# A change to a kernel

A Trainium2 kernel in raw Bass. Each change is traced through the code before it is run; then its result is given, and at the end why.

## The inputs

From the reference program:

~~~python
D_MODEL = 1024
BATCH = 1
SEQ = 1024
DEPTH = 2
DEC_BATCH = 8
DEC_SEQ = 8
PAST_LEN = 4096
PAGE_SIZE = 128
HEAD_DIM = 64
NSA_HEADS = 12
NSA_KV_HEADS = 2
NSA_GROUP = NSA_HEADS // NSA_KV_HEADS
NSA_WIDTH = NSA_HEADS * HEAD_DIM
NSA_KV_WIDTH = NSA_KV_HEADS * HEAD_DIM
CMP_BLOCK = 64
CMP_HIDDEN = 128
SLC_BLOCK = CMP_BLOCK
SLC_TOPN = 16
WINDOW = 512
Q_CHUNK = 64
FORCED_SCORE = 1e4
XATTN_HEADS = 4
XATTN_WIDTH = XATTN_HEADS * HEAD_DIM
N_MEM = 256
POOL_WINDOWS = (2, 4, 8, 16)
POOL_GROUPS = len(POOL_WINDOWS)
POOL_GROUP_DIM = 192
POOL_WIDTH = POOL_GROUPS * POOL_GROUP_DIM
POOL_STATE = max(POOL_WINDOWS) - 1
MIX_WIDTH = NSA_WIDTH + XATTN_WIDTH
NSA_IN_WIDTH = NSA_WIDTH + 6 * NSA_KV_WIDTH + 3 * NSA_HEADS + XATTN_WIDTH
POOL_IN_WIDTH = POOL_WIDTH + XATTN_WIDTH
D_FF = 2816
CONV_WIDTH = 3
REL_BUCKETS = 32
REL_MAX_DIST = 128
N_NSA_LAYERS = (DEPTH + 1) // 2
N_POOL_LAYERS = DEPTH // 2
EPS = 1e-6
NEG_INF = -1e30
kernel_name = 'nsa_pool_hybrid_decode_step'
~~~

The reference program's inputs, by name, type and shape:

~~~text
x_prompt: float32 [1, 1024, 1024]
x_sample: float32 [8, 8, 1024]
cache_nsa_kv: float32 [1, 320, 128, 4, 2, 64]
cache_nsa_win: float32 [1, 8, 512, 2, 2, 64]
cache_mem_kv: float32 [2, 8, 256, 2, 4, 64]
state_pool: float32 [1, 8, 15, 768]
state_ffn_conv: float32 [2, 8, 2, 5632]
page_table: int32 [8, 32]
mem_prompt: float32 [1, 256, 1024]
rel_bias: float32 [32, 12]
g_mix: float32 [2, 1024]
g_mem: float32 [2, 1024]
g_ffn: float32 [2, 1024]
w_in_nsa: float32 [1, 1024, 1828]
q_gain_nsa: float32 [1, 64]
k_gain_nsa: float32 [1, 64]
cmp_pos: float32 [1, 2, 64, 64]
cmp_w1: float32 [1, 2, 64, 64, 128]
cmp_b1: float32 [1, 2, 128]
cmp_w2: float32 [1, 2, 128, 64]
cmp_b2: float32 [1, 2, 64]
w_in_pool: float32 [1, 1024, 1024]
w_pool_grp: float32 [1, 4, 192, 192]
pool_scale: float32 [1, 768]
w_mem_kv: float32 [2, 1024, 512]
xq_gain: float32 [2, 64]
xk_gain: float32 [2, 64]
w_out: float32 [2, 1024, 1024]
w_up: float32 [2, 1024, 5632]
conv_w: float32 [2, 3, 5632]
conv_b: float32 [2, 5632]
w_down: float32 [2, 2816, 1024]
~~~

## The kernel

This version passes the check below. Parts that the changes do not touch are left out, as marked.

~~~python
from contextlib import ExitStack
import math
import numpy as np
import concourse.bass as bass
from concourse import mybir
F32 = mybir.dt.float32
F32R = mybir.dt.float32r
I32 = mybir.dt.int32
ALU = mybir.AluOpType
ACT = mybir.ActivationFunctionType
X = mybir.AxisListType.X
P = 128
D_MODEL = 1024
KC = D_MODEL // P
SEQ = 1024
B, L = 8, 8
TS = B * L
TE = SEQ + TS
T = TE + 4
QT = SEQ // P
PAST = 4096
PAGE = 128
PAGES = PAST // PAGE
HD = 64
G, R = 2, 6
H = G * R
# ... lines 27 to 31 left out
NCS = PAST // CB
# ... lines 33 to 37 left out
FC = DFF // P
PG = 192
NPC = 6
POOLW = (2, 4, 8, 16)
# ... lines 42 to 53 left out
TH = TE // 2
HP = TH // 2
KH = KC // 2
# ... lines 57 to 59 left out
PAIRS = (3, 3, 3, 2)
# ... lines 61 to 71 left out
Z_Q, Z_KS, Z_KW, Z_XQ, Z_KC, Z_VC, Z_VS, Z_VW, Z_GATE = 0, 6, 7, 8, 10, 11, 12, 13, 14
NZ = 15
# ... lines 74 to 99 left out
        self.nc, self.ctx, self.ins, self.outs = nc, ctx, ins, outs
# ... lines 101 to 129 left out
def load_pages(k, sp, b, pages, dst, loaded):
    with sp.Fori(0, PAGES // LOOKUP) as i:
        _, found = k.nc.values_load_multi_w_load_instructions(
            k.cst["page_table"][0:1, bass.ds(b * PAGES + i * LOOKUP, LOOKUP)], engines=(mybir.EngineType.SP,),
            min_val=0, max_val=k.n_pages - 1, skip_runtime_bounds_check_because="VectorE clamped the table to the pages that exist")
        for x in range(LOOKUP):
            sp.dma_start(dst[:, bass.ds(i * LOOKUP + x, 1), :].rearrange("p a n -> p (a n)"), pages[found[x]]).then_inc(loaded, 16)
def load_some_pages(k, eng, kind, b, a, e, pages, dst, loaded):
    _, found = k.nc.values_load_multi_w_load_instructions(
        k.cst["page_table"][0:1, b * PAGES + a:b * PAGES + e], engines=(kind,), min_val=0, max_val=k.n_pages - 1,
        skip_runtime_bounds_check_because="VectorE clamped the table to the pages that exist")
    for x in range(a, e):
        eng.dma_start(dst[:, x, :], pages[found[x - a]]).then_inc(loaded, 16)
# ... lines 143 to 155 left out
def load_constants(k, octx, names):
    for n in names:
        k.cst[n] = k.sb(octx, n, CONSTANTS[n])
    with ExitStack() as ctx:
        loaded = k.sem(ctx, "constants_loaded")
        block = ctx.enter_context(k.nc.Block())
        @block.sync
        def _(sp):
            for n in names:
                sp.dma_start(k.cst[n][:], k.ins[n]).then_inc(loaded, 16)
            sp.wait_ge(loaded, 16 * len(names))
# ... lines 167 to 178 left out
def load_near_bias(k, eng, loaded):
    src = bass.AP(k.row_dram.tensor, P - 1, [[H * RW - 1, P], [RW, H], [1, 256]])
    eng.dma_start(k.near_bias, src).then_inc(loaded, 16)
class Scaled:
    def __init__(self, k, ctx, x, out, gain, room, loaded=None):
        self.k, self.x, self.out, self.gain, self.loaded = k, x, out, gain, loaded
# ... lines 185 to 194 left out
    def act(self, act, between=lambda i: None):
        for i in range(KC):
            if self.loaded and i % 2 == 0:
                act.wait_ge(self.loaded[i // 2], 16)
            act.activation(self.out[0][:, i, :], self.x[:, i, :], ACT.Copy, scale=self.gain[:, i:i + 1]).then_inc(self.rounded, 1)
# ... lines 200 to 205 left out
        for done, cols, src, after in ((self.tail_rooted, slice(SEQ, T), self.tail(), self.tail_summed),
                                       (self.rooted, slice(0, SEQ), self.body(), self.summed)):
            act.wait_ge(after, 1)
            act.activation(self.rms[:, cols], src, ACT.Sqrt, bias=self.k.cst["norm_bias"][:, WHOLE:WHOLE + 1],
                           scale=self.k.cst["norm_scale"][:, WHOLE:WHOLE + 1]).then_inc(done, 1)
# ... lines 211 to 214 left out
    def dve(self, dve, between=lambda i: None):
        for i in range(KC):
            dve.wait_ge(self.rounded, i + 1)
            dve.scalar_tensor_tensor(out=self.out[1][:, i, :], in0=self.x[:, i, :], scalar=self.gain[:, i:i + 1],
                                     in1=self.out[0][:, i, :].bitcast(F32), op0=ALU.mult, op1=ALU.subtract).then_inc(self.split, 1)
# ... lines 220 to 247 left out
class Split:
# ... lines 249 to 252 left out
    def act(self, act):
        for rows, i in self.chunks:
            act.activation(self.out[0][0:rows, i, :], self.src[0:rows, i, :], ACT.Copy).then_inc(self.rounded, 1)
    def dve(self, dve):
        for n, (rows, i) in enumerate(self.chunks):
            dve.wait_ge(self.rounded, n + 1)
            dve.tensor_tensor(self.out[1][0:rows, i, :], self.src[0:rows, i, :], self.out[0][0:rows, i, :].bitcast(F32),
                              ALU.subtract).then_inc(self.split, 1)
# ... lines 261 to 264 left out
class Weights:
    def __init__(self, k, ctx, name, cols, over=None):
# ... lines 267 to 272 left out
        self.loaded = [k.sem(ctx, f"{name}_loaded{s}") for s in range(2)]
# ... lines 274 to 282 left out
    def load(self, sp, t, s, src, cols):
        sp.wait_ge(self.split, t + (self.base + 1))
        sp.dma_start(self.whole[:, s, 0:cols], src).then_inc(self.loaded[s], 16)
    def part(self, k, pool, t, j, s, cols):
        whole, high, low = (x[:, s, 0:cols] for x in (self.whole, self.high, self.low))
        pool.wait_ge(self.loaded[s], j * 16 + (self.base // 2 * 16 + 16))
# ... lines 289 to 291 left out
        pool.tensor_tensor(low, whole, high.bitcast(F32), ALU.subtract).then_inc(self.split, 1)
# ... lines 293 to 300 left out
    def multiply(self, pe, t, s, terms, out, ready=None, only=None):
        only = only or range(len(terms))
        if only[0] == 0:
            pe.wait_ge(self.split, t + (self.base + 3))
        for kk in only:
            rows, high, low = terms[kk]
# ... lines 307 to 322 left out
def project(k, name, w, w_src, n, terms, make_tokens, read, following=(), late_load=None, next_w=None, part_following=True, norm=None):
# ... lines 324 to 411 left out
                        dve.wait_ge(norm.squared, m + 1)
                        norm.accumulate(dve, m)
            else:
                pairs(dve, n, take)
    w.finish_stage(n, () if next_w else following)
    if next_w:
        next_w.finish_stage(0, following)
def page_rows(spare):
    row_len = 2 * L2 * G * 2
    return spare[:, :, :].rearrange("p a n -> p (a n)")[:, 0:(PAGES + 1) * row_len].rearrange("p (a n) -> p a n", a=PAGES + 1)
def head_roots(spare):
    return spare[:, :, :].rearrange("p b n -> p (b n)")[:, 0:CUT]
def head_cuts():
    return [(slice(HEAD_ROWS * cut, HEAD_ROWS * cut + HEAD_ROWS), cut * CUT, min(CUT, TE - cut * CUT)) for cut in range(CUTS)]
def first_stage(k, ctx, w, x, x_loaded, parts, z, gain, clamped, rows_loaded, head_rstd):
    nc, c = k.nc, k.cst
# ... lines 428 to 495 left out
    def half(h):
# ... lines 497 to 506 left out
    def _(sp):
        src = k.ins["mem"].rearrange("k p t -> p k t")
        for h in range(2):
            sp.dma_start(mem[:, half(h), :], src[:, half(h), :]).then_inc(mem_loaded[h], 16)
            for name in EARLY[3 * h:3 * h + 3]:
                sp.dma_start(c[name][:], k.ins[name]).then_inc(early_loaded, 16)
        for h in range(2):
            sp.dma_start(mem_w[:, half(h), :], k.ins["w_mem"][0][:, half(h), :]).then_inc(w_loaded[h], 16)
# ... lines 515 to 521 left out
        for h in range(2):
            sp.wait_ge(w_split[h], 1)
            sp.dma_start(mem_w[:, half(h), :], k.ins["w_mem"][1][:, half(h), :]).then_inc(w_loaded[2 + h], 16)
# ... lines 525 to 529 left out
        for layer in range(2):
# ... lines 531 to 537 left out
    def _(pool):
        w.start_pool(pool)
        for layer in range(2):
            pool.wait_ge(w_rounded, 2 * layer + 2)
            pool.tensor_tensor(w_low[layer][:, half(1), :], mem_w[:, half(1), :], w_high[layer][:, half(1), :].bitcast(F32),
                               ALU.subtract).then_inc(w_split[1], 1)
# ... lines 544 to 613 left out
    def _(act):
        act.wait_ge(early_loaded, 16 * len(EARLY))
        def squares(h):
            act.wait_ge(mem_loaded[h], 16)
            act.activation(sq[h][:, :, :], mem[:, half(h), :], ACT.Square).then_inc(squared, 1)
        def round_memory(layer, h):
            for i in range(h * HALF, (h + 1) * HALF):
                act.activation(mem_high[layer][:, i, :], mem[:, i, :], ACT.Copy, scale=c["g_mem"][:, layer, i:i + 1]).then_inc(mem_rounded, 1)
        def round_weights(layer, h):
            act.wait_ge(w_loaded[2 * layer + h], 16)
            act.activation(w_high[layer][:, half(h), :], mem_w[:, half(h), :], ACT.Copy).then_inc(w_rounded, 1)
# ... lines 625 to 676 left out
    def _(dve):
        def split_memory(layer, h):
            for i in range(h * HALF, (h + 1) * HALF):
                dve.wait_ge(mem_rounded, layer * KC + i + 1)
                dve.scalar_tensor_tensor(out=mem_low[layer][:, i, :], in0=mem[:, i, :], scalar=c["g_mem"][:, layer, i:i + 1],
                                         in1=mem_high[layer][:, i, :].bitcast(F32), op0=ALU.mult, op1=ALU.subtract).then_inc(mem_split, 1)
        def split_weights(layer):
            dve.wait_ge(w_rounded, 2 * layer + 1)
            dve.tensor_tensor(w_low[layer][:, half(0), :], mem_w[:, half(0), :], w_high[layer][:, half(0), :].bitcast(F32),
                              ALU.subtract).then_inc(w_split[0], 1)
# ... lines 687 to 747 left out
def front(k, z, zs, spare, comp_k, comp_v, w1, gates, rows_loaded):
# ... lines 749 to 757 left out
    with ExitStack() as ctx:
# ... lines 759 to 845 left out
        def _(pe):
# ... lines 847 to 888 left out
            def own_move(x):
                kv, g = x // G, x % G
# ... lines 891 to 933 left out
        def _(dve):
# ... lines 935 to 967 left out
            for b in range(1, B):
# ... lines 969 to 971 left out
                elif 3 <= b < 3 + 2 * G:
                    kv, g = (b - 3) // G, (b - 3) % G
# ... lines 974 to 1000 left out
        def _(act):
            def load_half(b, a=PAGES // 2, e=PAGES):
                load_some_pages(k, act, mybir.EngineType.Activation, b, a, e, k.ins["cmp_pages"], rows[b % 2], rows_loaded[b % 2])
# ... lines 1004 to 1026 left out
def prompt_attention(k, z, gates, area, comp_k, comp_v, mix):
    nc, c = k.nc, k.cst
    WK = WINDOW + P
# ... lines 1030 to 1038 left out
    UN = len(units)
    with ExitStack() as ctx:
# ... lines 1041 to 1100 left out
        def group_list(u):
            t = units[u][1]
            first = 0 if u % 2 == 0 else t - 4
# ... lines 1104 to 1113 left out
        def phase_list(x):
            wl, ws = (QT - x) * P, (x + 1) * P
            first = wl - WK
# ... lines 1117 to 1143 left out
        def bank(f, g):
# ... lines 1145 to 1165 left out
        def _(pe):
# ... lines 1167 to 1210 left out
            def values(a):
# ... lines 1212 to 1215 left out
                first = a == 0 or groups[a - 1][0] != u
# ... lines 1217 to 1241 left out
        def _(dve):
            dve.memset(mx[:], LOWEST)
            dve.memset(whole_lc[:], 0.0)
            dve.tensor_copy(ident_r[:, :], c["ident"][:, :]).then_inc(ident_rounded, 1)
# ... lines 1246 to 1343 left out
        def _(act):
# ... lines 1345 to 1363 left out
            def copy(a):
                act.wait_ge(turned, a + 1)
                n = len(groups[a][1]) * 2 * P
                act.activation(pt[:, a % 4, 0:n], turned_bank(a)[:, 0:n], ACT.Copy).then_inc(copied, 1)
            def place(u):
                i, t = units[u]
                act.wait_ge(valued, u + 1)
                act.activation(mix[:, i, t * P:(t + 1) * P], out(u), ACT.Copy).then_inc(placed, 1)
# ... lines 1372 to 1376 left out
            for p in range(NP):
                count = ends[2 * p + 1] - at
                ahead = [exponentials(u) for u in (2 * p + 3, 2 * p + 4) if u < UN]
                total = STEPS * len(ahead)
                for r in range(count):
# ... lines 1382 to 1386 left out
                    first, end = (total * max(0, y - later) // (count - later) for y in (r, r + 1))
# ... lines 1388 to 1393 left out
BUFFERS = 3
FREED = 8
class Past:
    def __init__(self, k, ctx, spare):
        self.kv = [spare.rearrange("p a n -> p (a n)")[:, 0:PAGES * 2 * P].rearrange("p (a n) -> p a n", a=PAGES)]
        self.kv += [k.sb(ctx, f"past_rows{s}", [P, PAGES, 2 * P])[:, :, :] for s in range(1, 2)]
        self.wk = k.sb(ctx, "window_keys", [P, 2, WINDOW])
        self.wv = k.sb(ctx, "window_values", [P, 2, 4, P])
        self.loaded = [k.sem(ctx, f"past_loaded{s}") for s in range(BUFFERS)]
    def load(self, k, sp, b, win_valued=None, pages_read=None):
        s = b % BUFFERS
        sp.dma_start(self.wk[:, b % 2, :], k.ins["win_k"][b]).then_inc(self.loaded[s], 16)
        if pages_read:
            for piece in range(PAGES // FREED):
                sp.wait_ge(pages_read[piece], b - BUFFERS + 1)
                load_some_pages(k, sp, mybir.EngineType.SP, b, piece * FREED, (piece + 1) * FREED, k.ins["kv_pages"], self.kv[s], self.loaded[s])
        else:
            load_pages(k, sp, b, k.ins["kv_pages"], self.kv[s], self.loaded[s])
        if win_valued:
            sp.wait_ge(win_valued, b - 1)
        sp.dma_start(self.wv[:, b % 2, :, :], k.ins["win_v"][b].rearrange("(a p) n -> p a n", p=P)).then_inc(self.loaded[s], 16)
    def wait_loaded(self, eng, b):
        eng.wait_ge(self.loaded[b % BUFFERS], (b // BUFFERS + 1) * 16 * (PAGES + 2))
def sample_attention(k, octx, zs, comp_k, comp_v, mix, past, spare, past_spare, first, following):
    nc, c = k.nc, k.cst
    WIN = WINDOW + L
    KEYS = PAST + L
    GL = G * L
    PARTS_OF_MAX = 9
    CHUNK = 512
    NS = 1 + PAST // CHUNK
    turn_groups = [[("w", a * P, P, a) for a in range(4)] + [("w", WINDOW, L, 4)]]
    key_tiles = [("s", a * P, P if a < PAGES else L, a) for a in range(PAGES + 1)]
    turn_groups += [key_tiles[a:a + 5] for a in range(0, PAGES + 1, 5)]
# ... lines 1428 to 1430 left out
    with ExitStack() as ctx:
        rows2 = k.sb(ctx, "past_rows2", [P, PAGES, 2 * P])
        past.kv.append(rows2[:, :, :])
        w = Weights(k, octx, "w_out0", KC * P, over=rows2)
        spare = spare.rearrange("p a n -> p (a n)")
# ... lines 1436 to 1495 left out
        pages_read = [k.sem(ctx, f"pages_read{x}") for x in range(PAGES // FREED - 1)] + [valued]
# ... lines 1497 to 1509 left out
        def outputs(b, x):
            return k.ps[0:ROWS, 6 + b % 2, x * P:(x + 1) * P]
        @block.sync
        def _(sp):
            for dst, name in ((sum_heads, "sum_heads"), (spread_heads, "spread_heads")):
                sp.dma_start(dst, k.ins[name]).then_inc(c_loaded, 16)
            for b in range(first, B):
                sp.wait_ge(scored, (b - 2) * NS + 1)
                past.load(k, sp, b, win_valued, pages_read if b >= BUFFERS else None)
            sp.wait_ge(valued, B - 2)
            w.load_next(sp, 0, following)
        @block.tensor
        def _(pe):
            w.start_pe(pe)
            ident = c["ident"]
            for _ in range(20):
                pe.transpose(k.ps[:, 7, 0:P], ident[:, :], ident[:, :])
            pe.wait_ge(queries, 1)
            for b in range(B):
                last = pe.matmul(block_scores()[:, b, :], qd[:, b, :], comp_k[:, b, :], start=True, stop=True)
            last.then_inc(blocks_scored, 1)
            pe.wait_ge(queries, 2)
            for b in range(B):
                pe.matmul(k.ps[0:ROWS, 1, b * 2 * L:(b + 1) * 2 * L], qd[:, b, :], zs[:, Z_KS:Z_KS + 2, of_sample(b)], start=True, stop=True)
# ... lines 1534 to 1558 left out
            def score(b, u):
# ... lines 1560 to 1563 left out
                if u == 0:
                    past.wait_loaded(pe, b)
# ... lines 1566 to 1578 left out
            def values(b, n):
# ... lines 1580 to 1584 left out
                for x, (what, _, w, tile) in enumerate(turn_groups[n]):
                    if what == "w":
                        out, end = outputs(b, 0), 4
                        mv = past.wv[:, b % 2, tile, :] if tile < end else newv[:, b, 1, :]
                    else:
                        out, end = outputs(b, 1), PAGES
                        mv = past.kv[s][:, tile, P:2 * P] if tile < end else newv[:, b, 0, :]
# ... lines 1592 to 1594 left out
                elif n in read_after:
                    last.then_inc(pages_read[read_after[n]], 1)
            def turn_back(b):
                pe.wait_ge(combined, b + 1)
                if b >= 1:
                    pe.wait_ge(placed, b)
                pe.transpose(k.ps[:, 3, 0:ROWS], os_[:, :], ident[0:ROWS, 0:ROWS]).then_inc(back, 1)
            pe.wait_ge(ready, 1)
            for u in range(NS):
                score(0, u)
            for b in range(B):
                def ahead(u):
                    if b + 1 < B:
                        score(b + 1, u)
                turn(b, 0)
                ahead(0)
                ahead(1)
                values(b, 0)
                turn(b, 1)
                ahead(2)
# ... lines 1615 to 1675 left out
        def _(dve):
# ... lines 1677 to 1692 left out
            dve.tensor_tensor(lc[:, :, :], lc[:, :, :], mm[:, :].rearrange("p (b o) -> p b o", o=1).broadcast_to([ROWS, B, NCS]),
                              ALU.subtract).then_inc(blocks_lowered, 1)
# ... lines 1695 to 1734 left out
            def take(b, u):
                at = b * NS + u
                bank = k.ps[0:ROWS, at % 3, :]
# ... lines 1738 to 1779 left out
            for b in range(B):
                def ahead(u):
# ... lines 1782 to 1784 left out
                ahead(0)
                ahead(1)
                if b:
                    combine(b - 1)
                ahead(2)
                for n in range(2, NG):
                    if n % 2 == 0:
                        copy(dve, b, n)
                    if n == 6 and b:
                        place(b - 1)
                    ahead(n + 1)
            combine(B - 1)
            place(B - 1)
    w.finish_stage(0, following)
    return w
def memory_attention(k, layer, xq, mix_out, past=None, ahead=0, reload=None):
    nc, c = k.nc, k.cst
    NB4 = 4
    STEPS = QT + B // NB4
    with ExitStack() as ctx:
        keys = k.sb(ctx, "sample_mem_keys", [P, B, 2, NMEM])
        vals = k.sb(ctx, "sample_mem_values", [P, B, 2, 2 * P])
        qd = k.sb(ctx, "mem_queries_diagonal", [P, 2, B, XH, L])
# ... lines 1808 to 1815 left out
        loaded = k.sem(ctx, "mem_rows_loaded")
# ... lines 1817 to 1827 left out
        stored = k.sem(ctx, "mem_mixed")
        reloaded = k.sem(ctx, "tokens_reloaded")
        block = ctx.enter_context(nc.Block())
        @block.sync
        def _(sp):
            sp.dma_start(keys[:], k.ins["cmem_k"][layer].rearrange("b p n -> p b n").rearrange("p b (c n) -> p b c n", c=2)).then_inc(loaded, 16)
            sp.dma_start(vals[:], k.ins["cmem_v"][layer].rearrange("b p n -> p b n").rearrange("p b (c n) -> p b c n", c=2)).then_inc(loaded, 16)
            for b in range(ahead):
                past.load(k, sp, b)
            if reload:
                sp.dma_start(reload[0][:], reload[1]).then_inc(reloaded, 16)
                sp.wait_ge(reloaded, 16)
        def score_view(n):
            return k.ps[:, 2 * (n % 2):2 * (n % 2) + 2, :].rearrange("p b n -> p (b n)")
        def head_at(y):
            return 2 * (y % 2) + y // 2
# ... lines 1844 to 1847 left out
        VALUES, BACK = 6, 7
        @block.tensor
        def _(pe):
            def score(n):
# ... lines 1852 to 1862 left out
                else:
                    if n == QT:
                        pe.wait_ge(placed, 1)
                        pe.wait_ge(loaded, 32)
# ... lines 1867 to 1884 left out
            def values(n, x):
# ... lines 1886 to 1897 left out
                else:
                    for xx in range(NB4):
                        b = (n - QT) * NB4 + xx
                        for mt in range(2):
                            last = pe.matmul(k.ps[32 * xx:32 * xx + 32, VALUES, 0:2 * P], pt[:, s, mt * P + 32 * xx:mt * P + 32 * xx + 32],
# ... lines 1903 to 1905 left out
            def turn_back(n):
                pe.wait_ge(normed, n + 1)
                if n >= 1:
                    pe.wait_ge(stored, n)
                for ch in range(2):
                    last = pe.transpose(k.ps[:, BACK, ch * P:(ch + 1) * P].bitcast(F32R), turn_o[:, n % 2, ch * P:(ch + 1) * P], ident_r[:, :])
                last.then_inc(back, 1)
            score(0)
            score(1)
            pe.wait_ge(ident_rounded, 1)
            turn(0, 0)
            turn(0, 1)
            score(2)
            for n in range(STEPS):
                turn(n + 1, 0)
                values(n, 0)
                turn(n + 1, 1)
                if n >= 1:
                    turn_back(n - 1)
                values(n, 1)
                score(n + 3)
            turn_back(STEPS - 1)
        @block.vector
        def _(dve):
            def maximum(n):
                if n >= STEPS:
                    return
                dve.wait_ge(scored, n + 1)
                heads = XH if n < QT else 1
# ... lines 1935 to 1949 left out
            def norm(n):
# ... lines 1951 to 1957 left out
                else:
                    dve.tensor_scalar(o[:, n % 2, :], k.ps[:, VALUES, 0:2 * P], rs[:, n % 4, 0:1], None, ALU.mult).then_inc(normed, 1)
            dve.tensor_copy(ident_r[:, :], c["ident"][:, :]).then_inc(ident_rounded, 1)
# ... lines 1961 to 1975 left out
        def _(act):
# ... lines 1977 to 1999 left out
            def copy_second(n):
# ... lines 2001 to 2005 left out
                act.activation(pt[:, 2 * (n % 2) + 1, :], k.ps[:, 5, :], ACT.Copy).then_inc(second_copied, 1)
# ... lines 2007 to 2015 left out
def pooled_input(k, w, w_src, x, x_saved, mix, xn, following):
# ... lines 2017 to 2026 left out
    with ExitStack() as ctx:
# ... lines 2028 to 2031 left out
        high = k.sb(ctx, "pooled_high", [P, NPC // 2, T], F32R)
        low = k.sb(ctx, "pooled_low", [P, NPC // 2, T], F32R)
        wh = k.sb(ctx, "pool_weights_high", [P, NPC, 3, P], F32R)
        wl = k.sb(ctx, "pool_weights_low", [P, NPC, 3, P], F32R)
        spare = x[:, :, :].rearrange("p a n -> p (a n)")
# ... lines 2037 to 2054 left out
        loaded = k.sem(ctx, "pool_loaded")
# ... lines 2056 to 2082 left out
        def _(sp):
            for name in POOLING:
                sp.dma_start(c[name][:], k.ins[name]).then_inc(loaded, 16)
            sp.dma_start(raw, k.ins["w_grp"]).then_inc(loaded, 16)
            sp.dma_start(pick[:], k.ins["head_pick"][:, 0:2, 0:HR]).then_inc(loaded, 16)
            sp.dma_start(spread_w[:], k.ins["head_spread"][0:HR, 0:2, :]).then_inc(loaded, 16)
# ... lines 2089 to 2099 left out
        def _(pool):
            w.start_pool(pool)
            pool.memset(mix[:, 3, TE:T], 0.0)
            for t in range(w.parted, NTILES):
# ... lines 2104 to 2113 left out
                if t == NTILES - 2:
                    pool.wait_ge(loaded, 16 * (len(POOLING) + 3))
                    pool.tensor_scalar(wh[:], raw, 1.0, None, ALU.mult)
                    pool.drain()
                    pool.tensor_tensor(wl[:], raw, wh[:].bitcast(F32), ALU.subtract).then_inc(weights_split, 1)
# ... lines 2119 to 2179 left out
        def _(dve):
# ... lines 2181 to 2195 left out
            def lower(n):
                ph, pl = parts_of(n)
                dve.wait_ge(rounded, n + 1)
                dve.tensor_tensor(pl, pooled[n], ph.bitcast(F32), ALU.subtract).then_inc(split, 1)
# ... lines 2200 to 2261 left out
        def _(act):
# ... lines 2263 to 2265 left out
            def round_high(n):
                act.wait_ge(done, n + 1)
                act.activation(parts_of(n)[0], pooled[n], ACT.Copy).then_inc(rounded, 1)
            def out(n):
                m = order[n]
                act.wait_ge(multiplied, n + 1)
                act.activation(in_cuts(mix[:, m, :]), cut_set(k, n % 2), ACT.Copy, scale=c["pool_scale"][:, m:m + 1]).then_inc(scaled, 1)
            def square(m, sq):
                act.wait_ge(taken, NPC + m + 1)
                act.activation(sq[:, 0:T], mix[:, NPC + m, :], ACT.Square).then_inc(squared, 1)
# ... lines 2276 to 2279 left out
            for n, ch in enumerate(order):
# ... lines 2281 to 2283 left out
                act.activation(es[:, :, 0:PST], state[:, ch, :].rearrange("p (b n) -> p b n", b=B), ACT.Copy).then_inc(state_placed, 1)
# ... lines 2285 to 2287 left out
                act.activation(tails[:, ch, PST:].rearrange("p (b n) -> p b n", b=B), es[:, :, L:ES], ACT.Copy).then_inc(tailed, 1)
                if 1 <= n <= 3:
                    round_high(n - 1)
            act.wait_ge(loaded, 16 * (len(POOLING) + 3))
# ... lines 2292 to 2307 left out
class FeedForwardSpace:
    def __init__(self, k, ctx, layer, space, x):
        self.k, self.layer, self.x = k, layer, x
# ... lines 2311 to 2351 left out
    def round_first(self, act, w, loaded, blocks):
        for n in blocks:
            act.wait_ge(w.loaded[n % 2], loaded)
            act.activation(self.ring(n, KH * P)[0], self.first_block(w, n), ACT.Copy).then_inc(self.w_rounded, 1)
    def split_first(self, pool, w, loaded, blocks):
        for n in blocks:
            high, low = self.ring(n, KH * P)
            pool.wait_ge(self.w_rounded, n + 1)
            pool.tensor_tensor(low, self.first_block(w, n), high.bitcast(F32), ALU.subtract).then_inc(self.w_split, 1)
# ... lines 2361 to 2376 left out
        return act.activation(self.channel(m), self.tokens(m), ACT.Copy, scale=self.gain[:, m:m + 1])
    def accumulate(self, dve, m):
        dve.drain()
        first = self.channel(0) if m == 1 else self.sum_of_squares
        dve.tensor_tensor(self.sum_of_squares, first, self.channel(m), ALU.add).then_inc(self.accumulated, 1)
# ... lines 2382 to 2388 left out
def feed_forward(k, layer, f, w, x, space, following=(), next_w=None, result=None, saved=None):
# ... lines 2390 to 2396 left out
    with ExitStack() as ctx:
# ... lines 2398 to 2438 left out
        d_rounded = k.sem(ctx, "gated_blocks_rounded")
        d_split = k.sem(ctx, "gated_blocks_split")
# ... lines 2441 to 2469 left out
        def source(q, piece):
            t, half, n = piece // 2, piece % 2, width(q)
# ... lines 2472 to 2511 left out
        def bank(q, which):
# ... lines 2513 to 2532 left out
        def down_block(p, j):
            row = 3 * down_slot(p, j)
            return tuple(t[:, row:row + PAIRS[p], :] for t in (th, tl))
        def wait_block_free(eng, p, j):
# ... lines 2537 to 2541 left out
            elif n < len(DOWN_SLOTS):
                eng.wait_ge(d_split, BLOCKS)
# ... lines 2544 to 2549 left out
        def gated_quadrants(p):
            if p == 0:
                n = PAIRS[0]
                return staged_high[:, 0:n, :], staged_high[:, n:2 * n, :], staged_low[:, 0:n, :], staged_low[:, n:2 * n, :]
            n = PAIRS[p]
            return tuple(staged[:, kk * n:kk * n + n, cols * TH:cols * TH + TH] for kk in range(2) for cols in range(2))
        def gated_raw(p, j):
            d11, d12, d21, d22 = gated_quadrants(p)
            row = 3 * down_slot(p, 2)
            return raw[:, row:row + PAIRS[p], :] if j == 2 else {0: d11, 1: d21, 3: d11, 4: d12, 5: d22, 6: d21}[j]
        def wait_staged(eng, p, j):
            if p == 0:
                eng.wait_ge(quadrant_staged[{0: 0, 1: 2, 5: 3}[j]], 16)
            else:
                eng.wait_ge(staged_loaded[{0: 0, 1: 2, 5: 3}[j]], 16 * p)
        def over_half(ap):
            return ap.rearrange("p (o n) -> p o n", o=1).broadcast_to([P, KH, TH])
        g_dram = k.gated_dram
        @block.sync
        def _(sp):
            for dst, name in ((conv_b, "conv_b"), (conv_w, "conv_w"), (conv_state, "conv_state")):
                sp.dma_start(dst[:], k.ins[name][:, layer]).then_inc(constants_loaded, 16)
            def stage_first(cols):
                sp.wait_ge(gated_stored, 16 * 2 * PAIRS[0])
                wait_product(sp, LAST, cols)
                for kk in range(2):
                    src = g_dram[kk * PAIRS[0]:(kk + 1) * PAIRS[0], :, cols * TH:cols * TH + TH].rearrange("k p t -> p k t")
                    sp.dma_start(gated_quadrants(0)[2 * kk + cols], src).then_inc(quadrant_staged[2 * kk + cols], 16)
            def stage(p):
                if p == 1:
                    sp.wait_ge(gated_stored, 16 * FC)
                else:
                    sp.wait_ge(d_split, BLOCKS * p)
# ... lines 2583 to 2611 left out
            if result is not None:
                for n in range(PER):
                    sp.wait_ge(x_added, BLOCKS * (PER * (len(PAIRS) - 1) + n + 1))
# ... lines 2615 to 2620 left out
        def _(pool):
            if following:
                next_w.start_pool(pool)
            def lower(q, j):
                high, low = ring(q, j)
                pool.wait_ge(w_rounded, FIRST_BLOCKS + place_of(q, j) + 1)
                pool.tensor_tensor(low, block_source(q, j), high.bitcast(F32), ALU.subtract).then_inc(w_split, 1)
            def first_sums(q):
# ... lines 2629 to 2634 left out
                pool.tensor_tensor(a21, a11, a21, ALU.subtract).then_inc(w_summed, 1)
            def second_sums(q):
                a11, a12, a21, a22 = (quarter(q, piece) for piece in range(4))
                pool.drain()
                pool.tensor_tensor(a11, total[:, 0:width(q) * P], a11, ALU.subtract).then_inc(w_summed, 1)
                pool.drain()
                pool.tensor_tensor(a12, a12, a11, ALU.subtract).then_inc(w_summed, 1)
# ... lines 2642 to 2645 left out
            pool.tensor_tensor(first_sum, total[:, 0:KH * P], quarter(1, 0), ALU.subtract).then_inc(w_summed, 1)
            for q, j in SEQUENCE:
                lower(q, j)
                if (q, j) == (1, 3):
                    pool.tensor_tensor(quarter(1, 1), quarter(1, 1), first_sum, ALU.subtract).then_inc(w_summed, 1)
# ... lines 2651 to 2667 left out
        def _(pe):
# ... lines 2669 to 2715 left out
            def product(q, j):
# ... lines 2717 to 2721 left out
                elif q >= FC and (q - FC) % PER == 0:
                    pe.wait_ge(d_split, BLOCKS * part_of(q) + DOWN_ORDER.index(j) + 1)
                wh, wl = ring(q, j)
                high, low = up_block(j) if q < FC else down_block(part_of(q), j)
                out = bank(q, "ABAEAEA"[j])
                first = j in (0, 1, 3)
# ... lines 2728 to 2739 left out
        def _(act):
            def round_weights(n):
# ... lines 2742 to 2753 left out
                act.activation(ring(q, j)[0], block_source(q, j), ACT.Copy).then_inc(w_rounded, 1)
            def round_rows(t, rows):
                src, (high, _) = FIRST[t]
                act.activation(high[:, rows, :], src[:, rows, :], ACT.Copy).then_inc(rounded, 1)
            def round_sum(j):
# ... lines 2759 to 2761 left out
                act.activation(up_block(j)[0], UP_RAW[j], ACT.Copy).then_inc(up_rounded, 1)
            def copy_first(what):
                n = ("C11", "C21", "C12", "C22").index(what)
                wait_product(act, 0, 2 + n % 2 + 4 * (n // 2))
                act.activation(in_two(ext[:, n % 2, 2 + n // 2 * TH:2 + n // 2 * TH + TH]), k.ps[:, 2 * n:2 * n + 2, 0:HP], ACT.Copy).then_inc(copied, 1)
            def copy(q, what):
# ... lines 2768 to 2775 left out
                act.activation(in_two(v[:, s, :]), bank(q, "E" if what == "V5" else "A"), ACT.Copy).then_inc(copied, 1)
            def last_quadrant(q):
                wait_product(act, q, BLOCKS - 1)
                act.wait_ge(gated, q)
                act.activation(in_two(ext[:, 1, 2:2 + TH]), bank(q, "A"), ACT.Copy).then_inc(copied, 1)
# ... lines 2781 to 2809 left out
            def round_gated(p, j):
                wait_block_free(act, p, j)
                if j in (0, 1, 5):
                    wait_staged(act, p, j)
                else:
                    act.wait_ge(d_made, 4 * p + GATED_ORDER[min(p, 1)].index(j) + 1)
                act.activation(down_block(p, j)[0], gated_raw(p, j), ACT.Copy).then_inc(d_rounded, 1)
            act.wait_ge(f.summed, 1)
            act.wait_ge(root_filled, 1)
            for rows, cols in ((P, slice(0, CHUNK - 1)), (TH - (CHUNK - 1) * P, slice(CHUNK - 1, CHUNK))):
                sums = k.ps[0:rows, 7, 0:2 * CHUNK].rearrange("p (h t) -> p h t", h=2)[:, :, cols]
                last = act.activation(root[0:rows, :, cols], sums, ACT.Sqrt, bias=c["norm_bias"][0:rows, WHOLE:WHOLE + 1],
                                      scale=c["norm_scale"][0:rows, WHOLE:WHOLE + 1])
            last.then_inc(rooted, 1)
# ... lines 2824 to 2828 left out
            for t in range(1, 4):
                for half in range(2):
                    act.wait_ge(normed, KH + 2 * t + half - 1)
                    round_rows(t, slice(2 * half, 2 * half + 2))
# ... lines 2833 to 2889 left out
        def _(dve):
# ... lines 2891 to 2897 left out
            for h in range(2):
# ... lines 2899 to 2901 left out
                dve.tensor_scalar(spread[:, h, full:TH], c["ident"][:, 0:TH - full], root[:, h, CHUNK - 1:CHUNK], None, ALU.mult).then_inc(inverted, 1)
# ... lines 2903 to 2907 left out
            def lower_rows(t, rows, n):
                src, (high, low) = FIRST[t]
                dve.wait_ge(rounded, n)
                dve.tensor_tensor(low[:, rows, :], src[:, rows, :], high[:, rows, :].bitcast(F32), ALU.subtract).then_inc(split, 1)
            def lower(j):
                high, low = up_block(j)
                dve.wait_ge(up_rounded, SUM_ORDER.index(j) + 1)
                dve.tensor_tensor(low, UP_RAW[j], high.bitcast(F32), ALU.subtract).then_inc(up_split, 1)
# ... lines 2916 to 2945 left out
            dve.tensor_tensor(x2, x4, x2, ALU.subtract).then_inc(made, 1)
# ... lines 2947 to 2962 left out
            def place(q, what):
# ... lines 2964 to 2967 left out
                dve.tensor_tensor(in_two(out), bank(q, "BAE"[("C11", "C22", "C12").index(what)]), in_two(v[:, s, :]), ALU.add).then_inc(added, 1)
            def first_sums(q):
# ... lines 2970 to 2976 left out
                dve.tensor_tensor(a21, a11, a21, ALU.subtract).then_inc(w_summed_dve, 1)
            def second_sums(q):
                a11, a12, a21, a22 = (quarter(q, piece) for piece in range(4))
                wait_split(dve, q, 1)
                dve.tensor_tensor(a11, total[:, 0:KH * P], a11, ALU.subtract).then_inc(w_summed_dve, 1)
                dve.drain()
                dve.tensor_tensor(a12, a12, a11, ALU.subtract).then_inc(w_summed_dve, 1)
# ... lines 2984 to 2995 left out
            def gate(q):
                dve.wait_ge(silued, q + 1)
                dve.tensor_tensor(y[:, 1, :], y[:, 0, :], y[:, 1, :], ALU.mult).then_inc(gated, 1)
            def lower_gated(p, j):
                high, low = down_block(p, j)
                dve.wait_ge(d_rounded, BLOCKS * p + DOWN_ORDER.index(j) + 1)
                dve.tensor_tensor(low, gated_raw(p, j), high.bitcast(F32), ALU.subtract).then_inc(d_split, 1)
            def gated_sum(p, j):
                d11, d12, d21, d22 = gated_quadrants(p)
                if j == 2:
                    wait_block_free(dve, p, 2)
                elif j in (3, 4):
                    dve.wait_ge((quadrant_staged if p == 0 else staged_loaded)[1 if j == 3 else 3], 16 * max(p, 1))
# ... lines 3009 to 3013 left out
                out, a, b = {3: (d11, d12, d11), 4: (d12, d22, d12), 2: (gated_raw(p, 2), d22, d11), 6: (d21, d21, gated_raw(p, 2))}[j]
                difference(out, a, b, d_made)
            def add(q, j):
                tile, half, which = ((0, 0, "A"), (0, 0, "B"), (0, 1, "A"), (1, 1, "E"), (1, 1, "A"), (0, 1, "E"), (1, 0, "A"))[j]
# ... lines 3018 to 3021 left out
                dve.tensor_tensor(xv, xv, bank(q, which), ALU.add).then_inc(x_added, 1)
# ... lines 3023 to 3075 left out
CONSTANTS = dict(
    page_table=[1, B * PAGES],
    ident=[P, P], ones=[P, P], halves=[P, P], edge_mask=[P, P], block_mask=[P, 32],
# ... lines 3079 to 3094 left out
def decoder(nc, ins, outs, n_pages):
    with ExitStack() as ctx:
        k = Kernel(nc, ctx, ins, outs)
        k.n_pages = n_pages
        k.ps = ctx.enter_context(nc.psum_tensor("banks", [P, 8, 512], F32))
        k.cst = {}
# ... lines 3101 to 3120 left out
        def first_two(src, cols):
            return [(src[s], cols) for s in range(2)]
        def first_up(layer):
            return [(ins["w_up"][layer, av * FC], KC * P) for av in range(2)]
        mix = x
        o0 = ctx.enter_context(ExitStack())
        with ExitStack() as l0:
            comp_k = k.sb(l0, "compressed_keys", [P, B + 1, NCS])
            comp_v = k.sb(l0, "compressed_values", [P, B + 1, P])
            zs = k.sb(l0, "z_samples", [P, NZ + 1, TS])
# ... lines 3131 to 3141 left out
            with ExitStack() as n:
                xn = two_parts(n, "in0", KC)
                first_stage(k, n, Weights(k, n, "w_in0", KC * P), x, x_loaded, xn, z, k.cst["g_mix"][:, 0, :], clamped, rows_loaded, head_roots(comp_v))
            with ExitStack() as n:
                area = k.sb(n, "compression_weights_then_tables", [P, 2, L2, P])
                gates = k.sb(n, "gates", [P, QT, R, G, 3])
                bias_views(k, area)
                front(k, z, zs, mix, comp_k, comp_v, area, gates, rows_loaded)
                prompt_attention(k, z, gates, area, comp_k, comp_v, mix)
            past = Past(k, l0, z[:, 0:Z_XQ, :])
            past_spare = z[:, 0:Z_XQ, :].rearrange("p a n -> p (a n)")[:, PAGES * 2 * P:PAGES * 2 * P + B * NBS]
            memory_attention(k, 0, z[:, Z_XQ:Z_XQ + 2, :], mix[:, R:R + 2, :], past, 2)
            w0 = sample_attention(k, o0, zs, comp_k, comp_v, mix, past, z[:, Z_XQ:, :], past_spare, 2, first_two(ins["w_out0"], KC * P))
        space = k.sb(ctx, "weight_space", [P, SPACE])
        ffn = [FeedForwardSpace(k, ctx, layer, space, x) for layer in range(2)]
        w = Weights(k, ctx, "weights", KC * P, over=space)
        with ExitStack() as n:
            parts = two_parts(n, "mixed0", KC)
            project(k, "w_out0", w0, ins["w_out0"], KC, whole_terms(parts, KC),
                    lambda ctx: Split(k, ctx, mix, parts, [(P, i) for i in range(KC)]), add, first_up(0), late_load=(x, ins["x"]), next_w=w, part_following=False, norm=ffn[0])
        w1 = Weights(k, ctx, "weights_again", KC * P, over=space)
        feed_forward(k, 0, ffn[0], w, x, space, first_two(ins["w_in1"], KC * P), w1, k.x_dram, k.x_saved)
        with ExitStack() as l1:
            mix = k.sb(l1, "mixed", [P, NPC + 2, T])
            with ExitStack() as n:
                pooled_input(k, w1, ins["w_in1"], x, k.x_saved, mix, two_parts(n, "in1", KC), first_two(ins["w_out1"], KC * P))
            memory_attention(k, 1, mix[:, NPC:NPC + 2, :], mix[:, NPC:NPC + 2, :], reload=(x, k.x_dram))
# ... lines 3169 to 3231 left out
def lay_out(a):
# ... lines 3233 to 3250 left out
    xq = wi[:, H * HD + 6 * P + 3 * H:]
    w0 = np.concatenate([qw, kvw[:, 2], kvw[:, 4], xq, kvw[:, 0], kvw[:, 1], kvw[:, 3], kvw[:, 5], gate.reshape(D_MODEL, P)], 1)
# ... lines 3253 to 3283 left out
    for g in range(len(POOLW)):
        half, mixed = slice(g % 2 * HD, (g % 2 + 1) * HD), len(POOLW) + g // 2
# ... lines 3286 to 3312 left out
    ins = {n: nc.dram_tensor(f"in_{n}", v.shape, mybir.dt.from_np(v.dtype), kind="ExternalInput").ap() for n, v in arrays.items()}
# ... lines 3314 to 3335 left out
~~~

## The check

Each version is built for the chip and then run in the instruction-level simulator with its race detector on. The run must end, and the outputs must be finite and agree with the reference within bounds. A version can fail by a data race, a semaphore race, a deadlock, NaN or inf, wrong values, a read of memory that it has not written, or a refusal by the build. The simulator fills memory that was never written with NaN and refuses most reads of bytes that still belong to an earlier tile.

## Change 1, to the kernel above

~~~diff
--- before.py
+++ after.py
@@ -2562,6 +2562,12 @@
                 eng.wait_ge(quadrant_staged[{0: 0, 1: 2, 5: 3}[j]], 16)
             else:
                 eng.wait_ge(staged_loaded[{0: 0, 1: 2, 5: 3}[j]], 16 * p)
+        BESIDE = PAIRS[0] * TH // 8
+        rounded_beside = k.ps[:, 0:8, HP:HP + BESIDE]
+        def beside_banks(p, j):
+            return p == 0 and j >= 2
+        def in_eight(ap):
+            return ap.rearrange("p a n -> p (a n)").rearrange("p (b n) -> p b n", b=8)
         def over_half(ap):
             return ap.rearrange("p (o n) -> p o n", o=1).broadcast_to([P, KH, TH])
         g_dram = k.gated_dram
@@ -2813,7 +2819,14 @@
                     wait_staged(act, p, j)
                 else:
                     act.wait_ge(d_made, 4 * p + GATED_ORDER[min(p, 1)].index(j) + 1)
-                act.activation(down_block(p, j)[0], gated_raw(p, j), ACT.Copy).then_inc(d_rounded, 1)
+                high = down_block(p, j)[0]
+                last = act.activation(high, gated_raw(p, j), ACT.Copy)
+                if beside_banks(p, j):
+                    act.drain()
+                    if j > 2:
+                        act.wait_ge(d_split, j)
+                    last = act.activation(rounded_beside, in_eight(high.bitcast(F32)), ACT.Copy)
+                last.then_inc(d_rounded, 1)
             act.wait_ge(f.summed, 1)
             act.wait_ge(root_filled, 1)
             for rows, cols in ((P, slice(0, CHUNK - 1)), (TH - (CHUNK - 1) * P, slice(CHUNK - 1, CHUNK))):
@@ -2999,7 +3012,11 @@
             def lower_gated(p, j):
                 high, low = down_block(p, j)
                 dve.wait_ge(d_rounded, BLOCKS * p + DOWN_ORDER.index(j) + 1)
-                dve.tensor_tensor(low, gated_raw(p, j), high.bitcast(F32), ALU.subtract).then_inc(d_split, 1)
+                if beside_banks(p, j):
+                    last = dve.tensor_tensor(in_eight(low), in_eight(gated_raw(p, j)), rounded_beside, ALU.subtract)
+                else:
+                    last = dve.tensor_tensor(low, gated_raw(p, j), high.bitcast(F32), ALU.subtract)
+                last.then_inc(d_split, 1)
             def gated_sum(p, j):
                 d11, d12, d21, d22 = gated_quadrants(p)
                 if j == 2:
~~~

### Trace

1. The diff, hunk by hunk.
- Hunk 1 defines `BESIDE`, the PSUM view `rounded_beside = k.ps[:, 0:8, HP:HP + BESIDE]` over all eight banks, `beside_banks` (p == 0, j >= 2) and the view `in_eight`.
- Hunk 2, ScalarE `round_gated`: for those blocks it adds a drain, a wait on `d_split`, and a copy of `high` into `rounded_beside`. The `d_rounded` increment moves to that copy.
- Hunk 3, VectorE `lower_gated`: for those blocks the second input is `rounded_beside` instead of `high`. The `d_split` increment is unchanged.

2. Numbers. TE = 1024 + 64 = 1088, TH = 544, HP = 272. `PAIRS[0]` = 3, so BESIDE = 3·544 // 8 = 204. The view covers columns 272 to 475 of each bank, inside 512. It holds 8·204 = 1632 = 3·544 values per partition, the size of one block of 3 rows of TH. The bank letters "ABAEAEA" and the seven entries in `add` give j = 0..6, so BLOCKS = 7 and the new path runs for j = 2, 3, 4, 5, 6.

3. Does `in_eight` merge its operands? `"p a n -> p (a n)"` needs rows that follow each other.
- `down_block` is `t[:, row:row + PAIRS[p], :]` of `th`, `tl`, with whole rows.
- `gated_raw(0, j)` is `raw[:, row:row + 3, :]` for j = 2. Otherwise it is a slice of `staged_high` or `staged_low` with whole rows.
- The declarations are left out. The DMA in `stage_first` moves `cols * TH:cols * TH + TH` into each quadrant, so the quadrants are TH wide. `high` is copied from `gated_raw` in the passing code, so it has the same shape.
- Whole-row slices merge if the row pitch is TH. The strided quadrants of p >= 1 are kept off this path by `p == 0`.

4. Are the operands legal? ScalarE writes float32 into PSUM, a 4-byte dtype, at byte offset 1088 of a bank, which is aligned. The VectorE subtract takes one PSUM input and one SBUF input. The Trainium skill's page "PSUM — Partial Sum Buffer" allows both engines to use PSUM, restricts their writes to 4-byte dtypes, and allows VectorE one PSUM tensor input. The step between banks is 512 elements along the partition. Nothing here calls for a refusal.

5. Is `high` read after it lands, and is the value right? The first activation writes `high`, `act.drain()` follows, and then the copy reads it. The drain closes the same-engine read-after-write. TensorE reads `high` after `d_split`, which follows `d_rounded`, now attached to the later copy. The value in `rounded_beside` equals `high.bitcast(F32)`, so `low` is unchanged.

6. Is the single buffer reused safely between ScalarE and VectorE? VectorE reads block j after `dve.wait_ge(d_rounded, DOWN_ORDER.index(j) + 1)`. ScalarE overwrites after `act.wait_ge(d_split, j)`. `DOWN_ORDER` is left out.
- With order 0..6: j = 3 waits for 3 increments (blocks 0, 1, 2), j = 4 for 4, and j = 6 for 6. Each overwrite then follows the previous read, and no wait asks for an increment that depends on itself.
- With another order the value j would differ from the position of the block, and the wait could be too weak or too strong.
- This pair is closed only for the identity order.

7. Do the new accesses overlap bytes of the products? `copy_first` reads `k.ps[:, 2 * n:2 * n + 2, 0:HP]` for n = 0..3. Products therefore lie in columns 0 to 271 of bank pairs (0,1), (2,3), (4,5), (6,7), on all 128 partitions. Columns 272 to 475 are disjoint from these, so the product data is not overwritten.

8. Do disjoint columns suffice? The same PSUM page says no. Two engines among TensorE write, ScalarE and VectorE on one bank and quadrant at once collide, even at different addresses and even read against read. It says to guard by bank and not by address. `rounded_beside` spans every bank and every quadrant. Any PSUM access by another engine that is not ordered against the new copy or the new subtract is therefore a conflict.

9. Is TensorE kept out while the new accesses run? The printed TensorE wait for the first down tile is `pe.wait_ge(d_split, BLOCKS * part_of(q) + DOWN_ORDER.index(j) + 1)` at q = FC. `bank` is left out, but any bank it returns lies in 0..7. Call the blocks of the order positions 0..6.
- After `d_split` reaches 1, TensorE may run `product(FC, ...)` for position 0 and write its bank.
- After it reaches n + 1, TensorE may write the bank for position n.
- ScalarE's copy for position n + 1 waits on `wait_block_free`, on `d_made` or the staging, and on `d_split`. With the identity order, j = 3 waits for `d_split` >= 3. That is the very count that releases `product(FC, 2)` into bank "A". One increment frees both engines into the same bank.
- The body of `wait_block_free` is partly left out. Its printed branch waits on `d_split`, and a free SBUF slot concerns earlier readers of that slot. It does not concern the product of the block just split.

10. The VectorE side shows the same gap. `lower_gated(0, j)` has one wait, on `d_rounded`, and then reads all eight banks. For j = 6 at the last position, `product(FC, 5)` was released by `d_split` >= 6 and writes bank "E". No printed line makes the subtract wait for that product. Only an `add(FC, 5)` placed ahead of it in VectorE's program could order the two, and that program order is left out. Such an order would still leave ScalarE's copy of step 9 without a printed wait on the products.

11. Other neighbours.
- ScalarE's copy can also meet VectorE's `add`, which reads `bank(q, ...)`.
- VectorE's new read can meet ScalarE's `copy` and `last_quadrant`, if the p = 0 rounding is interleaved with the final up tiles.
- In the old code neither `round_gated` nor `lower_gated` touched PSUM, and the diff adds no wait on a product, `copied`, `added` or `x_added`.
- `sums` in bank 7 is read before `rooted`, early in ScalarE's program, and its columns start at 0.

12. Remaining checks. The counts of `d_rounded` and `d_split` stay at one per block, so later waits such as `BLOCKS * p` keep their meaning. `rounded_beside` is written before each read through `d_rounded`. No SBUF is added. Matmuls address only their own columns, and a first matmul clears bits and not data, so the copied values survive.

13. Weighing. Shapes, bounds, operand legality and values close in steps 2 to 5 and 12. A deadlock or a byte-level race from `d_split, j` is possible only under an unseen order. The fault that the printed lines show is the bank conflict of steps 8 to 11. ScalarE writes and VectorE reads all eight banks while TensorE products, released by the same `d_split` counts, write those banks. It should arise at the first beside block, j = 2 or j = 3 in layer 0. The forecast is a PSUM bank conflict reported as a data race.

Verdict before the run: it fails with a data race (chance of passing: 17 in 100).

### Result

The version failed with a data race.

~~~text
PsumBankConflict: PSUM bank conflict (core 0): Activation WRITE(banks) and the earlier PE WRITE(banks) both use PSUM bank 0, partitions 0-31, and nothing orders them: the earlier instruction is PE instruction #9407 and engine Activation is only synchronized with PE instructions through #9342.
Prior Instruction I-20063 :  PE Matmult out=[dt.float32@banks_set:[[4096, 128], [1, 272]]] in=[dt.float32r@token_blocks_high_0_14247_set+7072:[[15232, 128], [1, 272]], dt.float32r@weight_blocks_low_0_14250_set+1664:[[2048, 128], [1, 128]]] start_tensor_calc=False stop_tensor_calc=False tile_size=(128, 128) tile_position=(0, 0) 
Current Instruction I-23264 : ACT Activation out=[dt.float32@banks_set+272:[[4096, 128], [512, 8], [1, 204]]] in=[dt.float32@token_blocks_high_0_14247_set+8160:[[15232, 128], [1, 1632]], 0, 1, 0] func=ActivationFunctionType.Copy  update:S[gated_blocks_rounded_299]++1
~~~

## Trying a fix

Step 9 found this fault. In the message, the Activation copy into `rounded_beside`, reading `high` at +8160, meets PE #9407 in bank 0 while ordered only through #9342. A repair must hold the copy behind the preceding down product, and behind VectorE's earlier bank reads (step 11).

~~~diff
--- before.py
+++ after.py
@@ -2439,4 +2439,5 @@
         d_rounded = k.sem(ctx, "gated_blocks_rounded")
         d_split = k.sem(ctx, "gated_blocks_split")
+        banks_left = k.sem(ctx, "banks_left_for_rounded")
         x_added = k.sem(ctx, "tokens_added")
         stored = k.sem(ctx, "tails_stored")
@@ -2824,6 +2825,8 @@
                 if beside_banks(p, j):
                     act.drain()
-                    if j > 2:
-                        act.wait_ge(d_split, j)
+                    at = DOWN_ORDER.index(j)
+                    act.wait_ge(banks_left, len([i for i in DOWN_ORDER[0:at + 1] if beside_banks(p, i)]))
+                    if at:
+                        wait_product(act, FC, DOWN_ORDER[at - 1])
                     last = act.activation(rounded_beside, in_eight(high.bitcast(F32)), ACT.Copy)
                 last.then_inc(d_rounded, 1)
@@ -3012,4 +3015,6 @@
             def lower_gated(p, j):
                 high, low = down_block(p, j)
+                if beside_banks(p, j):
+                    dve.drain().then_inc(banks_left, 1)
                 dve.wait_ge(d_rounded, BLOCKS * p + DOWN_ORDER.index(j) + 1)
                 if beside_banks(p, j):
~~~

Each copy now follows the preceding product, and `d_split` releases the next product only after VectorE's read, so TensorE stays out between. The increment on VectorE's drain puts its earlier reads before the copy and replaces the `d_split, j` wait. The main risk is a deadlock: if ScalarE rounds the previous product's weights, or VectorE frees its bank, only after this block, the new wait never ends. The left-out program order likely interleaves them. Chance of passing: 50 in 100.

The patched version failed with a data race.

~~~text
PsumBankConflict: PSUM bank conflict (core 0): Activation WRITE(banks) and the earlier PE WRITE(banks) both use PSUM bank 0, partitions 0-31, and nothing orders them: the earlier instruction is PE instruction #9413 and engine Activation is only synchronized with PE instructions through #9396. Two engines may not access one 2048-byte PSUM bank within the same 32-partition quadrant at the same time, reads included and whether or not their bytes overlap (here partitions 0-127 on PE and 0-127 on Activation): the bank is one single-ported RAM per partition and the hardware does not arbitrate. On trn2 the NEFF runs to completion and NRT reports TRAINIUM_NC_ERROR_TYPE_PSUM_COLLISION (NRT_EXEC_COMPLETED_WITH_ERR, code 1004), a colliding read can return corrupted data and a colliding Activation or DVE write is mostly dropped; measured for every pairing of a PE write, an Activation read or write and a DVE read or write in one block, clean across quadrants and across banks. Order the two with a semaphore wait, or put them on different banks. (neuron-cc's scheduler fences such pairs, in a pass c
~~~

### A second try, on top of the first

The run shows that the patch fell short: Activation's count rose from #9342 to #9396, yet PE #9413 still writes bank 0 beside the copy. The new wait names the product of `FC` and the preceding block, and takes it for the last one before TensorE stops at `d_split`. The printed TensorE wait applies only where `(q - FC) % PER == 0`, so products of other down tiles over already split blocks pass freely. A down product holds 18 matmuls (3 rows, 3 terms, 2 halves); #9397 to #9414 is likely such a product, placed by `SEQUENCE` between the awaited one and `(FC, j)`. That order is left out. A repair must wait for the entry of `SEQUENCE` immediately before `(FC, j)`; `(FC, j)` itself cannot start before VectorE's read. The message is cut at the end.

~~~diff
--- before.py
+++ after.py
@@ -2827,6 +2827,7 @@
                     at = DOWN_ORDER.index(j)
                     act.wait_ge(banks_left, len([i for i in DOWN_ORDER[0:at + 1] if beside_banks(p, i)]))
-                    if at:
-                        wait_product(act, FC, DOWN_ORDER[at - 1])
+                    order = list(SEQUENCE)
+                    before = order[order.index((FC, j)) - 1]
+                    wait_product(act, before[0], before[1])
                     last = act.activation(rounded_beside, in_eight(high.bitcast(F32)), ACT.Copy)
                 last.then_inc(d_rounded, 1)
~~~

The wait now covers every product that TensorE can run before `(FC, j)`, whatever tiles are interleaved, and `d_split` holds `(FC, j)` back until VectorE has read the copy. The first beside copy should then pass. A deadlock remains possible at a later block, if the awaited product needs weights that ScalarE rounds, or a bank that VectorE empties, only afterwards. Those orders are left out, so the chance is near even. Chance of passing: 50 in 100.

The patched version passed the check.

The run confirms that waiting for the `SEQUENCE` entry before `(FC, j)` ends the conflict without deadlock; the patched version was not run on a chip. The first try's "so TensorE stays out between" was false: #9413 still wrote bank 0. That TensorE follows `SEQUENCE`, and that `wait_product` takes an entry of it as its arguments, were guesses at left-out lines. The patch cures the fault, keeps the PSUM copy and gives up its overlap with earlier products. The `banks_left` hunk was never tested alone.

## Why change 1 failed

The deciding rule is that two engines on one bank and quadrant must be ordered whatever the addresses; the Trainium skill's page "PSUM — Partial Sum Buffer" states it. Before the change `round_gated` and `lower_gated` touched SBUF only, so they needed no order against the products' writes into the banks.

A chip would be harmed when the two writes overlap in time (not run). The page reports a collision error for this pairing at disjoint columns, measured on one host, and says the ScalarE write is mostly dropped.

The trace in hindsight. Steps 8 and 9 decided it: all eight banks are touched and the diff adds no wait on a product.

Step 6 is false in "closed only for the identity order". The order 1, 0, 2, 3, 4, 5, 6 gives the same waits, because blocks 0 and 1 stay off the new path. Steps 1 and 9 give every new copy the added wait on `d_split`, which is false for j = 2, since that wait stands under `if j > 2`. Step 10 is false in "Only an `add(FC, 5)`": a wait of ScalarE on that product ahead of its `d_rounded` increment would order VectorE's subtract too, and the patch orders it in this way.

Steps 6, 9 and 10 rested on the left-out `DOWN_ORDER`, `bank` and `wait_block_free`. The messages name no j, so the pair j = 3 and `product(FC, 2)` is unconfirmed. The second run shows that waiting for the product of the preceding block of `FC` is not enough.

The first message settles step 3 for `high` (one run of 1632) and step 7 for bank 0 (272 columns). The VectorE read of step 10 and the buffer reuse of step 6 were never reported. The patched version keeps both, under its added waits, and passes.

To carry over. When a change parks scratch data in unused columns of PSUM banks that hold matmul outputs, list every bank and quadrant the new view spans. Then look for a wait, or a chain of waits, that puts each new ScalarE or VectorE access before or after every access of another engine to the same bank and quadrant, since disjoint columns give no protection. Where the matmuls come first, the wait has to cover the last of them into those banks and quadrants, which may belong to another tile.
